# A change to a kernel

A Trainium2 kernel in raw Bass for eight cores. Each change is traced through the code before it is run; then its result is given, and at the end why.

## The inputs

From the reference program:

~~~python
D_MODEL = 1024
BATCH = 8
SEQ = 2048
DEPTH = 1
CHUNK = 64
Q_BLOCK = 128
N_MEM = 256
N_DIFF_HEADS = 4
DIFF_V_DIM = D_MODEL // 2 // N_DIFF_HEADS
DIFF_QK_DIM = DIFF_V_DIM // 2
N_FOX_HEADS = 4
FOX_HEAD_DIM = D_MODEL // 2 // N_FOX_HEADS
N_CROSS_HEADS = 4
CROSS_HEAD_DIM = D_MODEL // N_CROSS_HEADS
N_BUCKETS = 32
MAX_DISTANCE = 128
N_GROUPS = 4
EXPERTS_PER_GROUP = 4
N_EXPERTS = N_GROUPS * EXPERTS_PER_GROUP
TOP_K_IN_GROUP = 2
D_EXPERT = D_MODEL // 2
FORGET_BIAS_INIT = 2.0
EPS = 1e-6
NEG_INF = -1e30
DIFF_WIDTH = N_DIFF_HEADS * DIFF_V_DIM
FOX_WIDTH = N_FOX_HEADS * FOX_HEAD_DIM
MIX_WIDTH = DIFF_WIDTH + FOX_WIDTH
COL_SIZES = [
    N_DIFF_HEADS * 2 * DIFF_QK_DIM,
    N_DIFF_HEADS * 2 * DIFF_QK_DIM,
    DIFF_WIDTH,
    FOX_WIDTH,
    FOX_WIDTH,
    FOX_WIDTH,
    N_FOX_HEADS,
]
IN_COLS = sum(COL_SIZES)
SPLITS = [int(v) for v in np.cumsum(COL_SIZES)[:-1]]
def setup_inputs(seed: int = 0) -> dict:
    key = jax.random.key(seed)
    ks = iter(jax.random.split(key, 48))
    L, D = DEPTH, D_MODEL
    def nrm(shape, scale):
        return scale * jax.random.normal(next(ks), shape, jnp.float32)
    def gain(shape):
        return 1.0 + nrm(shape, 0.02)
    return {
        "x": nrm((BATCH, SEQ, D), 1.0),
        "mem": nrm((BATCH, N_MEM, D), 1.0),
        "rel_bias": nrm((N_BUCKETS, N_DIFF_HEADS), 0.5),
        "norm_mix_g": gain((L, D)),
        "w_in": nrm((L, D, IN_COLS), D ** -0.5),
        "b_forget": FORGET_BIAS_INIT + nrm((L, N_FOX_HEADS), 0.1),
        "diff_q_norm_g": gain((L, DIFF_QK_DIM)),
        "diff_k_norm_g": gain((L, DIFF_QK_DIM)),
        "diff_lambda_q1": nrm((L, DIFF_QK_DIM), 0.1),
        "diff_lambda_k1": nrm((L, DIFF_QK_DIM), 0.1),
        "diff_lambda_q2": nrm((L, DIFF_QK_DIM), 0.1),
        "diff_lambda_k2": nrm((L, DIFF_QK_DIM), 0.1),
        "diff_subln_g": gain((L, DIFF_V_DIM)),
        "fox_q_norm_g": gain((L, FOX_HEAD_DIM)),
        "fox_k_norm_g": gain((L, FOX_HEAD_DIM)),
        "fox_out_norm_g": gain((L, FOX_HEAD_DIM)),
        "w_out": nrm((L, MIX_WIDTH, D), MIX_WIDTH ** -0.5),
        "norm_cross_g": gain((L, D)),
        "norm_mem_g": gain((L, D)),
        "w_cq": nrm((L, D, D), D ** -0.5),
        "w_ckv": nrm((L, D, 2 * D), D ** -0.5),
        "cross_q_norm_g": gain((L, CROSS_HEAD_DIM)),
        "cross_k_norm_g": gain((L, CROSS_HEAD_DIM)),
        "w_co": nrm((L, D, D), D ** -0.5),
        "norm_ffn_g": gain((L, D)),
        "w_group_router": nrm((L, D, N_GROUPS), D ** -0.5),
        "b_group_router": nrm((L, N_GROUPS), 0.01),
        "w_expert_router": nrm((L, D, N_EXPERTS), D ** -0.5),
        "b_expert_router": nrm((L, N_EXPERTS), 0.01),
        "w_exp_gate": nrm((L, N_EXPERTS, D, D_EXPERT), D ** -0.5),
        "w_exp_up": nrm((L, N_EXPERTS, D, D_EXPERT), D ** -0.5),
        "w_exp_down": nrm((L, N_EXPERTS, D_EXPERT, D), D_EXPERT ** -0.5),
    }
~~~

## The kernel

This version passes the check below. Parts that the changes do not touch are left out, as marked.

~~~python
import math
from contextlib import ExitStack
import numpy as np
import concourse.bass as bass
import concourse.mybir as mybir
from concourse.bass_utils import run_bass_kernel_spmd
F32 = mybir.dt.float32
BF16 = mybir.dt.bfloat16
AF = mybir.ActivationFunctionType
ALU = mybir.AluOpType
AX = mybir.AxisListType
S = 2048
D = 1024
NT = 16
NEG = -30000.0
EPS = 1e-6
LAM_INIT = 0.8 - 0.6 * math.exp(0.0)
class Signal:
    def __init__(self, nc, name, counted):
        self.sem = nc.alloc_semaphore(name)
        self.name = name
        self.count = 0
        self.table = {}
        self.counted = counted
    def at(self, *event, by=1):
        self.count += by
        self.table[event] = self.count
        return self.sem
    def no(self, *event):
        if self.counted is None:
            return 0
        return self.counted[self.name][event]
    def all(self):
        if self.counted is None:
            return 0
        return max(self.counted[self.name].values())
class Stream:
    def __init__(self, engine):
        self.e = engine
        self.passed = {}
    def wait_ge(self, signal, value):
        if value > self.passed.get(signal.name, 0):
            self.passed[signal.name] = value
            self.e.wait_ge(signal.sem, value)
def _t5_bucket_np(rel):
    nb = 16
    max_exact = 8
    ret = (rel > 0).astype(np.int32) * nb
    n = np.abs(rel)
    nf = np.maximum(n, 1).astype(np.float32)
    large = max_exact + (np.log(nf / np.float32(max_exact)) / np.float32(math.log(128 / max_exact))
                         * np.float32(nb - max_exact)).astype(np.int32)
    large = np.minimum(large, nb - 1)
    return ret + np.where(n < max_exact, n, large)
B_ID, B_BLK, B_ONE, B_STRI, B_IOTA, B_MF, B_MD = (128 * i for i in range(7))
F_TRI, F_ONE = 0, 128
P_PP, P_LAM, P_BF, P_RT, P_C15, P_GAIN, P_RB = 0, 10, 266, 270, 290, 294, 550
P_W = 554
NSLOT, PER = 4, 12
NTILE = NSLOT * PER
R_IOTA, R_STRI, R_TOK, R_PRI, R_THR, R_LT, R_P = 0, 128, 256, 288, 292, 308, 564
R_W = 566
def _make_consts():
    p = np.arange(128)[:, None]
    f = np.arange(128)[None, :]
    ones = np.ones((128, 128), dtype=np.float32)
    half = np.concatenate([(p == f), ((p // 64) == (f // 64)), ones, (p < f), f * ones, np.where(p <= f, 0.0, NEG),
                           np.where((p >= 64) & (f < 64), NEG, 0.0)], axis=1).astype(np.float32)
    full = np.concatenate([(p <= f), ones], axis=1).astype(np.float32)
    line = np.zeros((32, 384), dtype=np.float32)
    line[_t5_bucket_np((127 - np.arange(384)).astype(np.int32)), np.arange(384)] = 1.0
    return half, full, line
def _make_route_consts():
    c = np.zeros((128, R_W), dtype=np.float32)
    p = np.arange(128)[:, None]
    c[:, R_IOTA:R_IOTA + 128] = np.arange(128)
    c[:, R_STRI:R_STRI + 128] = p < np.arange(128)
    c[:, R_TOK:R_TOK + 32] = np.arange(32) % 16
    c[:, R_PRI:R_PRI + 4] = 4 - np.arange(4)
    c[:, R_THR:R_THR + 16] = 128 * np.arange(16)
    c[:, R_LT:R_LT + 256] = (np.arange(16)[None, :] < np.arange(16)[:, None]).reshape(1, 256)
    c[:, R_P:R_P + 1] = p
    c[:, R_P + 1:R_P + 2] = p + 1
    return c
def moe_tiles():
    return [(slot * PER + pos, slot) for pos in range(PER) for slot in range(NSLOT) if slot * PER + pos < NTILE - 1]
def head_cols(H):
    if H < 4:
        return (H * 128, 512 + H * 128, 1024 + H * 128)
    h = H - 4
    return (1536 + h * 128, 2048 + h * 128, 2560 + h * 128)
PAIRS = [(4, 5), (6, 7), (0, 0), (1, 1), (2, 2), (3, 3)]
FOX = 2
STEPS = [(I, j) for I in range(4) for j in range(4 * I + 4)]
# ... lines 95 to 104 left out
    def head(f):
        return [("A", f, tg) for tg in range(4)]
    def memory(k):
        return [("mA", 2 * k), ("mA", 2 * k + 1)]
    def values(k):
        return [("mV", k, 0), ("mV", k, 1)]
    chunks = sum([head(f) for f in range(12)], []) + memory(0) + head(12) + head(13) + memory(1) + head(14) + values(0) + head(15) + values(1)
    after = {2: [("gate", 1)], 4: [("biasT",)], 8: [("split",)], 12: [("turnk", 0)], 14: [("turnk", 1)], 16: [("turnq", 0)], 18: [("turnq", 1)]}
    last = None
    for n, st in enumerate(chunks):
# ... lines 115 to 117 left out
        last = st if st[0] != "mV" else None
        walk += after.get(n, [])
    return walk
def attention_walk():
    steps = [(p, n) for p in range(6) for n in range(len(STEPS))]
    walk = []
    later = []
    ended = []
    last = None
    for k in range(len(steps) + 2):
        if k < len(steps):
            walk.append(("S",) + steps[k])
        if k >= 2:
            p, n = steps[k - 2]
            I, j = STEPS[n]
            if j == 0 and ended and ended[0] != last:
                walk.append(("T",) + ended.pop(0))
            walk.append(("AV", p, n))
            if j == 4 * I + 3:
                last = (p, I)
                walk.append(("O", p, I))
                later.append([4, "R", p, I])
                if I == 3:
# ... lines 141 to 151 left out
CONVERTS = [8, 30]
# ... lines 153 to 172 left out
def cross_walk():
    units = [(tg, h) for tg in range(4) for h in range(4)]
    walk = []
    for u in range(17):
        if u < 16:
            walk.append(("S",) + units[u])
        if u >= 1:
            walk.append(("AV",) + units[u - 1])
    return walk
def numbered(walk, kinds):
    return {st: k for k, st in enumerate([st for st in walk if st[0] in kinds])}
def build_program(counted=None):
    nc = bass.Bass("TRN2", target_bir_lowering=False)
    def din(name, shape):
        return nc.dram_tensor(name, list(shape), F32, kind="ExternalInput").ap()
# ... lines 188 to 204 left out
    out_d = nc.dram_tensor("out", [S, D], F32, kind="ExternalOutput").ap()
    wgu_d = nc.dram_tensor("wgu", [16 * 128, 8192], BF16, kind="Internal").ap()
    wdn_d = nc.dram_tensor("wdn", [16 * 128, 4096], BF16, kind="Internal").ap()
    y_d = nc.dram_tensor("yrows", [(NTILE - 1) * 128, D], F32, kind="Internal").ap()
    bt_d = nc.dram_tensor("btline", [128 * 1536], F32, kind="Internal").ap()
    h_d = nc.dram_tensor("hrows", [S, D], BF16, kind="Internal").ap()
    es = ExitStack()
    def sb(name, shape, dt=F32):
        return es.enter_context(nc.sbuf_tensor(name, list(shape), dt))
# ... lines 214 to 233 left out
    bta = sb("bt", [128, 2048], BF16)
# ... lines 235 to 241 left out
    ident, blk, ones = half[:, B_ID:B_ID + 128], half[:, B_BLK:B_BLK + 128], half[:, B_ONE:B_ONE + 128]
# ... lines 243 to 249 left out
    ET = [eta[:, 1024 * i:1024 * (i + 1)] for i in range(4)]
    wring = [wrall[:, 4096 * i:4096 * (i + 1)] for i in range(3)]
    wslot = [wrall[:, 1024 * i:1024 * (i + 1)] for i in range(12)]
    wcq = [wring[1][:, 0:2048], wring[1][:, 2048:4096], aux[:, 0:2048], aux[:, 2048:4096]]
    hT = mixT
    qT = big[:, 0:16384].rearrange("p (h s) -> p h s", s=S)
    kT = big[:, 16384:32768].rearrange("p (h s) -> p h s", s=S)
    vaug = big[:, 32768:49408].rearrange("p (t h w) -> p t h w", h=8, w=130)
    kaug, qaug = aux[:, 0:2048], aux[:, 2048:4096]
    oF = aux[:, 4096:6144].bitcast(F32)
    BTh, BTl = (bta[:, 1024 * i:1024 * (i + 1)].rearrange("p (h q) -> p h q", q=256) for i in range(2))
    memT = aux[:, 4096:6144].rearrange("p (c n) -> p c n", n=256)
    augk = aux[:, 6144:8192].rearrange("p (t n) -> p t n", n=128)
    augq = eta[:, 0:2048].rearrange("p (t n) -> p t n", n=128)
    wv = [big[:, 16384 + 4096 * i:16384 + 4096 * (i + 1)] for i in range(2)]
    xst = [big[:, 24576 + 2048 * i:24576 + 2048 * (i + 1)].bitcast(F32) for i in range(4)]
    BTf = big[:, 6144:8192].bitcast(F32).rearrange("p (h q) -> p h q", q=256)
    btl = big[:, 8192:8192 + 3072].bitcast(F32).rearrange("p (h v) -> p h v", v=384)
    rbB = rsa[0:32, 0:512].rearrange("p (h n) -> p h n", n=128)
    gB = bta[:].bitcast(F32)
# ... lines 270 to 274 left out
    psall = nc.alloc_psum_tensor("ps", [128, 4096], F32)
# ... lines 276 to 279 left out
    def pair(b):
        return psall[:, 512 * b:512 * (b + 2)].rearrange("p (c q) -> p c q", q=512)
    accAB = psall[:, 2048:3072].rearrange("p (c q) -> p c q", q=512)[:, :, 0:390].rearrange("p c (t w) -> p c t w", w=130)
    accC = ps[6][:, 0:260].rearrange("p (c w) -> p c w", w=130)
    def acc(c, t):
        return ps[4 + c][:, 130 * t:130 * t + 129] if t < 3 else ps[6][:, 130 * c:130 * c + 129]
# ... lines 286 to 292 left out
    NY = len(yb)
    xrow = [aux[:, 1024 * i:1024 * (i + 1)] for i in range(4)]
    hrow = ET + [vflat[:, 0:1024], vflat[:, 1024:2048]]
    NH = len(hrow)
# ... lines 297 to 305 left out
    RT = rsb[0]
    RU = rsb[1]
# ... lines 308 to 311 left out
    def signal(name):
        s = Signal(nc, name, counted)
        signals.append(s)
        return s
# ... lines 316 to 340 left out
    bias_done = signal("bias_done")
# ... lines 342 to 349 left out
    exp_done = signal("exp_done")
# ... lines 351 to 358 left out
    res_added = signal("res_added")
    cq_mm = signal("cq_mm")
    cq_sq = signal("cq_sq")
    cq_ss = signal("cq_ss")
    cq_rstd = signal("cq_rstd")
    cq_out = signal("cq_out")
    cs_mm = signal("cs_mm")
    cs_exp = signal("cs_exp")
    cv_mm = signal("cv_mm")
    cv_recip = signal("cv_recip")
    cv_out = signal("cv_out")
    route_mm = signal("route_mm")
    route_v = signal("route_v")
    route_a = signal("route_a")
    rank_mm = signal("rank_mm")
    table_mm = signal("table_mm")
    rows_zeroed = signal("rows_zeroed")
    rows_turned = signal("rows_turned")
    xT_done = signal("xT_done")
# ... lines 378 to 408 left out
    s_use = numbered(walk, ("S",))
# ... lines 410 to 415 left out
    def cq_bank(u):
        return 2 + 2 * (u % 2) if u < NT - 6 else 2 * ((u - (NT - 6)) % 3)
    cwalk = cross_walk()
    c_use = numbered(cwalk, ("S",))
    c_back = {k: st[1:] for st, k in c_use.items()}
    norms = [(0, t) for t in range(NT)] + [(1, t) for t in range(2)] + [(2, t) for t in range(NT)] + [(3, t) for t in range(NT)]
    norm_no = {st: n for n, st in enumerate(norms)}
    norm_dst = [hT, memT, hT2, hT2]
    def norm_row(stage, t):
        return xrow[t % 4] if stage == 3 else xn[norm_no[stage, t] % 2]
    def norm_src(stage, t):
        return xst[norm_no[stage, t] % 4] if stage < 2 else xres[:, t, :]
    def heads(p):
        return PAIRS[p] if p < FOX else PAIRS[p][:1]
    out_third = [2, 0]
    tiles = moe_tiles()
    n_sent = len(tiles)
    def bc4(ap2):
        return ap2.unsqueeze(2).broadcast_to([128, NT, 4])
    pri = rcst[:, R_PRI:R_PRI + 4].unsqueeze(1).broadcast_to([128, NT, 4])
    mg, eg, sel, m1 = (RT[:, 64 * i:64 * (i + 1)].rearrange("p (t g) -> p t g", g=4) for i in range(4))
    m2 = RT[:, 256:320].rearrange("p (t g) -> p t g", g=4)
# ... lines 438 to 443 left out
    def sp_program(sp):
        e = sp.e
        def load_rows(stage, t):
            n = norm_no[stage, t]
            if n >= 4:
                sp.wait_ge(row_scaled, row_scaled.no(*norms[n - 4]))
            src = x_d if stage == 0 else mem_d
            e.dma_start(out=xst[n % 4], in_=src[t * 128:(t + 1) * 128, :]).then_inc(got_x[n % 4].at(stage, t, by=16), 16)
        def load_gain(stage):
            e.dma_start(out=gains[stage], in_=norm_gain[stage].partition_broadcast(128)).then_inc(got_gain[stage].at(by=16), 16)
# ... lines 454 to 456 left out
        for t in range(2, 10):
            load_rows(0, t)
        sp.wait_ge(line_done, line_done.all())
        e.dma_start(out=bt_d.rearrange("(p r) -> p r", r=1536), in_=btl.rearrange("p h v -> p (h v)")).then_inc(line_stored.at(by=16), 16)
        for t in range(10, NT):
            load_rows(0, t)
        sp.wait_ge(line_stored, line_stored.all())
        for h in range(4):
            e.dma_start(out=BTf[:, h, :],
                        in_=bt_d[127:127 + 128 * 1535].rearrange("(p r) -> p r", r=1535)[:, 384 * h:384 * h + 256]).then_inc(got_bias.at(h, by=16), 16)
        load_gain(1)
        load_rows(1, 0)
        load_rows(1, 1)
        e.dma_start(out=rcst[:], in_=rcst_d[:, :]).then_inc(got_rcst.at(by=16), 16)
        sp.wait_ge(aug_turned, aug_turned.all())
        sp.wait_ge(proj_mm, proj_mm.all())
        load_gain(2)
        for p in range(6):
            sp.wait_ge(score_mm, score_mm.no(p, len(STEPS) - 1))
            if p == 5:
                load_gain(3)
            for H in heads(p):
                for t in (H, H + 8):
                    e.dma_start(out=xres[:, t, :], in_=x_d[t * 128:(t + 1) * 128, :]).then_inc(got_xres[t].at(by=16), 16)
        for t in range(NT):
            sp.wait_ge(row_scaled, row_scaled.no(3, t))
            e.dma_start(out=h_d[t * 128:(t + 1) * 128, :], in_=xrow[t % 4]).then_inc(row_stored[t % 4].at(t, by=16), 16)
        for i, (a, slot) in enumerate(tiles):
            sp.wait_ge(y_lower, y_lower.no(i))
            sp.wait_ge(y_upper, y_upper.no(i))
            e.dma_start(out=y_d[a * 128:(a + 1) * 128, :], in_=yb[i % NY]).then_inc(sent[i % NY].at(i, by=16), 16)
        sp.wait_ge(out_stored, out_stored.all())
    def pool_program(po):
        e = po.e
        def load_f(f):
            if f >= 12:
                po.wait_ge(proj_mm, proj_mm.no("A", f - 12, 3))
            e.dma_start(out=wslot[f % 12], in_=wqk_d[f]).then_inc(got_f[f % 12].at(f, by=16), 16)
        def load_third(k, src, what):
            e.dma_start(out=wring[k], in_=src).then_inc(got_third[k].at(*what, by=16), 16)
        def convert(n):
            ex, k = divmod(n, 3)
            dst = wgu_d[ex * 128:(ex + 1) * 128, k * 4096:(k + 1) * 4096] if k < 2 else wdn_d[ex * 128:(ex + 1) * 128, :]
            e.dma_start(out=dst, in_=w_exp_d[ex][:, k * 4096:(k + 1) * 4096]).then_inc(converted.at(n, by=16), 16)
        e.dma_start(out=half[:], in_=half_d[:, :]).then_inc(got_half.at(by=16), 16)
        e.dma_start(out=wv[0], in_=wvp_d[0]).then_inc(got_wv[0].at(by=16), 16)
# ... lines 503 to 534 left out
                convert(done)
                done += 1
            if f == 13:
                po.wait_ge(proj_mm, proj_mm.no("mA", 3))
                load_third(2, w_out_d[0], ("out", 0))
        load_third(0, w_out_d[1], ("out", 1))
        po.wait_ge(proj_mm, proj_mm.all())
        for h in range(2):
            e.dma_start(out=wcq[h], in_=w_cq_d[h]).then_inc(got_cq[h].at(by=16), 16)
        for st in walk:
            if st[0] == "AV":
                pace = st
            elif st[0] == "convert":
                po.wait_ge(value_mm, value_mm.no(pace[1], pace[2]))
                convert(st[1])
                if pace[1] == FOX and got_cq[2].count == 0:
                    for h in range(2, 4):
                        e.dma_start(out=wcq[h], in_=w_cq_d[h]).then_inc(got_cq[h].at(by=16), 16)
        for st in qwalk:
            if st[0] == "res":
# ... lines 555 to 564 left out
        def load_gu(i):
            a, slot = tiles[i]
            e.indirect_dma_start(out=wgu[slot], out_offset=None, in_=wgu_d, in_offset=bass.IndirectOffsetOnAxis(ap=idxw[:, a:a + 1], axis=0),
                                 bounds_check=last_weight, oob_is_err=False).then_inc(got_gu[slot].at(i, by=16), 16)
        def load_dn(i):
            a, slot = tiles[i]
            e.indirect_dma_start(out=wdn[slot], out_offset=None, in_=wdn_d, in_offset=bass.IndirectOffsetOnAxis(ap=idxw[:, a:a + 1], axis=0),
                                 bounds_check=last_weight, oob_is_err=False).then_inc(got_dn[slot].at(i, by=16), 16)
        def gather(i):
            a, _ = tiles[i]
            if i >= NH:
                po.wait_ge(rows_turned, rows_turned.no(i - NH))
            e.indirect_dma_start(out=hrow[i % NH], out_offset=None, in_=h_d, in_offset=bass.IndirectOffsetOnAxis(ap=idxt[:, a:a + 1], axis=0),
                                 bounds_check=last_token, oob_is_err=False).then_inc(got_rows[i % NH].at(i, by=16), 16)
        po.wait_ge(row_turned, row_turned.all())
        po.wait_ge(row_ss, row_ss.all())
# ... lines 581 to 617 left out
        for t in range(NT):
            if t >= 4:
                po.wait_ge(tail_added, tail_added.no(t - 4, 1))
            for k in range(2):
                e.indirect_dma_start(out=tail[2 * (t % 4) + k], out_offset=None, in_=y_d,
                                     in_offset=bass.IndirectOffsetOnAxis(ap=idxy[:, 16 * k + t:16 * k + t + 1], axis=0),
                                     bounds_check=last_y, oob_is_err=False).then_inc(got_tail[t % 4].at(t, k, by=16), 16)
    def pe_program(pe):
        e = pe.e
        def turn(stage, t):
            n = norm_no[stage, t]
            b = n % 2
            pe.wait_ge(row_scaled, row_scaled.no(stage, t))
            if stage == 2 and t >= 1:
                pe.wait_ge(col_stored, col_stored.no(*norms[n - 1]))
            elif n >= 2:
                pe.wait_ge(col_stored, col_stored.no(*norms[n - 2]))
            for c in range(8):
                i = e.transpose(out=psb[7 if stage == 2 else 6 + b][:, c * 128:(c + 1) * 128], in_=norm_row(stage, t)[:, c * 128:(c + 1) * 128], identity=ident)
            i.then_inc(row_turned.at(stage, t), 1)
        def wait_bank(st):
            u = p_use[st]
            if 2 <= u < 4:
                pe.wait_ge(line_done, line_done.all())
            elif u >= 4:
                b = p_back[u - 4]
                if b[0] == "V":
                    pe.wait_ge(v_out, v_out.no(*b[1:]))
                else:
                    pe.wait_ge(proj_out, proj_out.no(b))
            return ps[u % 4]
        flf = fl[:].rearrange("p t h -> p (t h)")
        pe.wait_ge(got_half, got_half.all())
        for st in start:
# ... lines 652 to 745 left out
        pe.wait_ge(aug_done, aug_done.all())
        pe.wait_ge(bias_done, bias_done.all())
        for st in walk:
            if st[0] == "S":
                _, p, n = st
                I, j = STEPS[n]
                i0 = max(4 * I, j)
                nb = 4 * I + 4 - i0
                ncol = nb * 128
                k = s_use[st]
                if k >= 2:
                    pe.wait_ge(exp_done, exp_done.no(*s_back[k - 2][1:]))
                dst = psS[k % 2]
                keys, cols = slice(j * 128, (j + 1) * 128), slice(i0 * 128, i0 * 128 + ncol)
                if p >= FOX:
                    near = max(0, min(nb, 2 - (i0 - j)))
                    for c in range(2):
                        rows = slice(64 * c, 64 * c + 64)
                        i = e.matmul(dst[:, c, 0:ncol], lhsT=kT[rows, PAIRS[p][0], keys], rhs=qT[rows, PAIRS[p][0], cols], start=True, stop=(near == 0))
                    if near:
                        off = (i0 - j) * 128
                        for part in (BTh, BTl):
                            for c in range(2):
                                i = e.matmul(dst[:, c, 0:near * 128], lhsT=ident, rhs=part[:, PAIRS[p][0], off:off + near * 128], start=False, stop=(part is BTl))
                else:
                    for c, H in enumerate(PAIRS[p]):
                        e.matmul(dst[:, c, 0:ncol], lhsT=kT[:, H, keys], rhs=qT[:, H, cols], start=True, stop=False)
                    for c, H in enumerate(PAIRS[p]):
                        r0 = 32 * (H - 4)
                        i = e.matmul(dst[:, c, 0:ncol], lhsT=kaug[r0:r0 + 32, keys], rhs=qaug[r0:r0 + 32, cols], start=False, stop=(i0 != j))
                    if i0 == j:
                        for c in range(2):
                            i = e.matmul(dst[:, c, 0:128], lhsT=ident, rhs=maskf, start=False, stop=True)
                i.then_inc(score_mm.at(p, n), 1)
            elif st[0] == "AV":
                _, p, n = st
                I, j = STEPS[n]
                i0 = max(4 * I, j)
                pe.wait_ge(exp_done, exp_done.no(p, n))
                g = group_no[p, I]
                et = ET[s_use["S", p, n] % 4].rearrange("p (c q) -> p c q", q=512)
                for t in range(i0 - 4 * I, 4):
                    i = 4 * I + t
                    if j == 0 and g >= 1 and t in (0, 3):
                        pe.wait_ge(acc_out, acc_out.no(*groups[g - 1], t))
                    for c in range(2):
                        m = e.matmul(acc(c, t), lhsT=et[:, c, (i - i0) * 128:(i - i0 + 1) * 128], rhs=vaug[:, j, PAIRS[p][c], 0:129],
                                     start=(j == 0 and (t == 0 or (t == 3 and c == 0))), stop=(j == i and (t == 2 or (t == 3 and c == 1))))
# ... lines 794 to 802 left out
        def residual(which, t, hf):
            u = t * 2 + hf
            third = out_third[hf]
            ring = 2 if which == 0 else 3
            if u < 2:
                pe.wait_ge(got_third[third], got_third[third].no("out" if which == 0 else "co", hf))
            if u >= ring:
                pe.wait_ge(res_added, res_added.no(which, (u - ring) // 2, (u - ring) % 2))
            wsl = wring[third].rearrange("p (c n) -> p c n", n=512)
            for c in range(8):
                i = e.matmul(ps[u % ring], lhsT=mixT[:, c, t * 128:(t + 1) * 128], rhs=wsl[:, c, :], start=(c == 0), stop=(c == 7))
            i.then_inc(res_mm.at(which, t, hf), 1)
        pe.wait_ge(mixed, mixed.all())
        pe.wait_ge(acc_out, acc_out.all())
        for st in qwalk:
# ... lines 818 to 850 left out
        for st in cwalk:
# ... lines 852 to 890 left out
        pe.wait_ge(res_added, res_added.all())
        pe.wait_ge(route_v, route_v.no("mask"))
        e.matmul(ps[1][:, 0:272], lhsT=stri, rhs=maskb, start=True, stop=False)
        for t in range(NT):
# ... lines 895 to 905 left out
        def turn_rows(i):
            pe.wait_ge(got_rows[i % NH], got_rows[i % NH].no(i))
            if i >= 1:
                pe.wait_ge(xT_done, xT_done.no(i - 1))
            for c in range(8):
                m = e.transpose(out=psb[6][:, c * 128:(c + 1) * 128], in_=hrow[i % NH][:, c * 128:(c + 1) * 128], identity=ident)
            m.then_inc(rows_turned.at(i), 1)
# ... lines 913 to 951 left out
    def act_program(ac):
        e = ac.e
        def rows(stage, t):
            n = norm_no[stage, t]
            if stage < 2:
# ... lines 957 to 961 left out
            total, root = (sm[:, 2 * (n % 4) + i:2 * (n % 4) + i + 1] for i in range(2))
            e.activation(out=junk, in_=norm_src(stage, t), func=AF.Square, accum_out=total).then_inc(row_ss.at(stage, t), 1)
            ac.wait_ge(row_ss, row_ss.no(stage, t))
            e.activation(out=root, in_=total, func=AF.Ln, scale=1.0 / D, bias=EPS).then_inc(row_rstd.at("ln", stage, t), 1)
            ac.wait_ge(row_rstd, row_rstd.no("ln", stage, t))
            e.activation(out=root, in_=root, func=AF.Exp, scale=-0.5).then_inc(row_rstd.at(stage, t), 1)
        flf = fl[:].rearrange("p t h -> p (t h)")
        first = [(st[1], st[2]) for st in start if st[0] == "row"]
# ... lines 970 to 975 left out
        for st in start:
            if st[0] == "row":
                if ahead:
                    rows(*ahead.pop(0))
            elif st[0] == "bias":
                ac.wait_ge(made_lam, made_lam.no("sums"))
                e.activation(out=lams[:, 2:4], in_=lams[:, 0:2], func=AF.Exp).then_inc(lam_exp.at(), 1)
            elif st[0] == "V":
                _, t, hf = st
                ac.wait_ge(proj_mm, proj_mm.no(*st))
                e.activation(out=vaug[:, t, 4 * hf:4 * hf + 4, 0:128], in_=ps[p_use[st] % 4].rearrange("p (h n) -> p h n", n=128),
                             func=AF.Copy).then_inc(v_out.at(t, hf), 1)
            elif st[0] == "gate" and st[1] == 0:
                ac.wait_ge(gate_pre, gate_pre.all())
                e.activation(out=flf, in_=flf, func=AF.Exp, scale=-1.0).then_inc(gate_log.at("exp"), 1)
                ac.wait_ge(gate_log, gate_log.no("exp"))
                e.activation(out=flf, in_=flf, func=AF.Ln, bias=1.0).then_inc(gate_log.at("log"), 1)
            elif st[0] in ("A", "mA"):
                q = q_use[st]
                ac.wait_ge(proj_mm, proj_mm.no(*st))
                if q >= 2:
                    ac.wait_ge(ss_mm, ss_mm.no(q_back[q - 2]))
                e.activation(out=sqb[q % 2], in_=ps[p_use[st] % 4], func=AF.Square).then_inc(sq_done.at(st), 1)
            elif st[0] == "B":
                a = st[1]
# ... lines 1001 to 1008 left out
                rs = rsb[q % 2][:, 0:cols]
                e.activation(out=rs, in_=ps[5 + 2 * (q % 2)][:, 0:cols], func=AF.Ln, scale=1.0 / width, bias=EPS).then_inc(rstd.at("ln", a), 1)
                ac.wait_ge(rstd, rstd.no("ln", a))
                e.activation(out=rs, in_=rs, func=AF.Exp, scale=-0.5).then_inc(rstd.at(a), 1)
        ac.wait_ge(aug_turned, aug_turned.all())
        for st in walk:
            if st[0] == "S":
# ... lines 1016 to 1022 left out
                et = ET[k % 4].rearrange("p (c q) -> p c q", q=512)
                e.activation(out=et[:, :, 0:ncol], in_=psS[k % 2][:, :, 0:ncol], func=AF.Exp).then_inc(exp_done.at(p, n), 1)
            elif st[0] == "R":
                _, p, I = st
# ... lines 1027 to 1029 left out
                if g >= 1:
                    b = groups[g - 1]
                    ac.wait_ge(on_done, on_done.no(*b))
                e.activation(out=hss[:, 8:8 + 4 * nh], in_=hss[:, 0:4 * nh], func=AF.Ln, scale=1.0 / 128, bias=EPS).then_inc(head_root.at("ln", p, I), 1)
                ac.wait_ge(head_root, head_root.no("ln", p, I))
                e.activation(out=hss[:, 8:8 + 4 * nh], in_=hss[:, 8:8 + 4 * nh], func=AF.Exp, scale=-0.5).then_inc(head_root.at(p, I), 1)
        for st in qwalk:
            if st[0] == "row":
                rows(2, st[1])
            elif st[0] == "qS":
# ... lines 1040 to 1042 left out
                if u >= 1:
                    ac.wait_ge(cq_ss, cq_ss.no(*cq_back[u - 1]))
                e.activation(out=sqa[:].rearrange("p (b n) -> p b n", n=512), in_=pair(cq_bank(u)), func=AF.Square).then_inc(cq_sq.at(tg, h), 1)
            elif st[0] == "qB":
                _, tg, h = st
                u = cq_use["qA", tg, h]
                ac.wait_ge(cq_ss, cq_ss.no(tg, h))
                if u >= 2:
                    ac.wait_ge(cq_out, cq_out.no(*cq_back[u - 2]))
                e.activation(out=rsb[u % 2], in_=ps[6], func=AF.Ln, scale=1.0 / 256, bias=EPS).then_inc(cq_rstd.at("ln", tg, h), 1)
                ac.wait_ge(cq_rstd, cq_rstd.no("ln", tg, h))
                e.activation(out=rsb[u % 2], in_=rsb[u % 2], func=AF.Exp, scale=-0.5).then_inc(cq_rstd.at(tg, h), 1)
        ac.wait_ge(row_turned, row_turned.no(2, NT - 1))
        ac.wait_ge(cq_out, cq_out.all())
        for st in cwalk:
            if st[0] == "S":
# ... lines 1059 to 1061 left out
                if u >= 4:
                    ac.wait_ge(cv_mm, cv_mm.no(*c_back[u - 4]))
                e.activation(out=ET[u % 4].rearrange("p (m n) -> p m n", n=512), in_=pair(0), func=AF.Exp).then_inc(cs_exp.at(tg, h), 1)
            elif st[0] == "AV":
                _, tg, h = st
                u = c_use["S", tg, h]
                ac.wait_ge(cv_mm, cv_mm.no(tg, h))
                if u >= 2:
                    ac.wait_ge(cv_out, cv_out.no(*c_back[u - 2]))
                e.activation(out=rsb[u % 2], in_=ps[4 + 3 * (u % 2)], func=AF.Ln).then_inc(cv_recip.at("ln", tg, h), 1)
                ac.wait_ge(cv_recip, cv_recip.no("ln", tg, h))
                e.activation(out=rsb[u % 2], in_=rsb[u % 2], func=AF.Exp, scale=-1.0).then_inc(cv_recip.at(tg, h), 1)
        for t in range(NT):
            rows(3, t)
        ac.wait_ge(route_v, route_v.no("eg"))
        e.activation(out=eg, in_=eg, func=AF.Exp).then_inc(route_a.at("eg"), 1)
        ac.wait_ge(route_v, route_v.no("dd"))
        e.activation(out=e2, in_=dd, func=AF.Exp).then_inc(route_a.at("e2"), 1)
        ac.wait_ge(route_v, route_v.no("A"))
        e.activation(out=V1[:, :, 0:NTILE], in_=A1, func=AF.Copy, scale=rcst[:, R_P + 1:R_P + 2]).then_inc(route_a.at("VP"), 1)
        def store_xT(i):
            ac.wait_ge(rows_turned, rows_turned.no(i))
            if i >= 2:
                ac.wait_ge(gu_mm, gu_mm.no(i - 2, 1))
            e.activation(out=xTb[i % 2], in_=psb[6].rearrange("p (c n) -> p c n", n=128), func=AF.Copy).then_inc(xT_done.at(i), 1)
        ac.wait_ge(route_v, route_v.all())
        store_xT(0)
        for i in range(n_sent + 1):
            if i < n_sent:
                ac.wait_ge(gu_mm, gu_mm.no(i, 0))
                if i >= 2:
                    ac.wait_ge(a_done, a_done.no(i - 2))
                e.activation(out=sil[i % 2], in_=ps[i % 2][:], func=AF.Silu).then_inc(silu_done.at(i), 1)
                if i + 1 < n_sent:
                    store_xT(i + 1)
            if i >= 1:
                ac.wait_ge(down_mm, down_mm.no(i - 1, 0))
                if i - 1 >= NY:
                    ac.wait_ge(sent[(i - 1) % NY], sent[(i - 1) % NY].no(i - 1 - NY))
                e.activation(out=yb[(i - 1) % NY][:, 0:512], in_=ps[4][:], func=AF.Copy).then_inc(y_lower.at(i - 1), 1)
        for t in range(NT):
            ac.wait_ge(tail_added, tail_added.no(t, 1))
            e.dma_start(out=out_d[t * 128:(t + 1) * 128, :], in_=xres[:, t, :]).then_inc(out_stored.at(t, by=16), 16)
    def dve_program(dv):
        e = dv.e
        def scale_row(stage, t):
            n = norm_no[stage, t]
            dv.wait_ge(got_gain[stage], got_gain[stage].all())
            if n >= 2:
                dv.wait_ge(row_turned, row_turned.no(*norms[n - 2]))
            if stage == 3 and t >= 4:
                dv.wait_ge(row_stored[t % 4], row_stored[t % 4].no(t - 4))
            root = sm[:, 2 * (n % 4) + 1:2 * (n % 4) + 2]
            dv.wait_ge(row_rstd, row_rstd.no(stage, t))
            e.scalar_tensor_tensor(out=norm_row(stage, t), in0=norm_src(stage, t), scalar=root, in1=gains[stage],
                                   op0=ALU.mult, op1=ALU.mult).then_inc(row_scaled.at(stage, t), 1)
        def store_cols(stage, t):
            b = 1 if stage == 2 else norm_no[stage, t] % 2
            dv.wait_ge(row_turned, row_turned.no(stage, t))
            e.tensor_copy(out=norm_dst[stage][:, :, t * 128:(t + 1) * 128],
                          in_=psb[6 + b].rearrange("p (c n) -> p c n", n=128)).then_inc(col_stored.at(stage, t), 1)
        def parameters():
            dv.wait_ge(got_par, got_par.all())
            e.tensor_copy(out=rbB, in_=par[0:32, P_RB:P_RB + 4].unsqueeze(2).broadcast_to([32, 4, 128])).then_inc(made_lam.at("rbB"), 1)
            for lo, hi, f in ((0, 1, 64 ** -0.5), (2, 3, 128 ** -0.5), (6, 8, 256 ** -0.5)):
                e.tensor_scalar(out=pp[:, lo:hi], in0=pp[:, lo:hi], scalar1=f, scalar2=None, op0=ALU.mult).then_inc(made_lam.at("pp", lo), 1)
            e.tensor_scalar(out=gfree[0], in0=gfree[0], scalar1=1.0 - LAM_INIT, scalar2=None, op0=ALU.mult).then_inc(made_lam.at("gain"), 1)
            for k in range(2):
                e.tensor_tensor(out=lamw[:, 2 * k, :], in0=lamw[:, 2 * k, :], in1=lamw[:, 2 * k + 1, :], op=ALU.mult).then_inc(made_lam.at("prod", k), 1)
            dv.wait_ge(made_lam, made_lam.no("prod", 1))
            e.reduce_sum(out=lams[:, 0:1], in_=lamw[:, 0, :], axis=AX.X).then_inc(made_lam.at("sum0"), 1)
            e.reduce_sum(out=lams[:, 1:2], in_=lamw[:, 2, :], axis=AX.X).then_inc(made_lam.at("sums"), 1)
        def split_decay():
# ... lines 1135 to 1138 left out
            for r in range(3):
                e.tensor_copy(out=k4[:, :, :, r], in_=cumL[:]).then_inc(aug_set.at("part", r), 1)
                dv.wait_ge(aug_set, aug_set.no("part", r))
                if r < 2:
                    e.tensor_tensor(out=cumL[:], in0=cumL[:], in1=k4[:, :, :, r], op=ALU.subtract).then_inc(aug_set.at("rest", r), 1)
                    dv.wait_ge(aug_set, aug_set.no("rest", r))
            for r in range(3):
                e.tensor_scalar(out=q4[:, :, :, 3 + r], in0=k4[:, :, :, r], scalar1=-1.0, scalar2=None, op0=ALU.mult).then_inc(aug_set.at("minus", r), 1)
        for st in start:
# ... lines 1148 to 1151 left out
            elif st[0] == "bias":
# ... lines 1153 to 1156 left out
                dv.wait_ge(lam_exp, lam_exp.all())
                e.tensor_tensor(out=lams[:, 4:5], in0=lams[:, 2:3], in1=lams[:, 3:4], op=ALU.subtract).then_inc(made_lam.at("diff"), 1)
                dv.wait_ge(made_lam, made_lam.no("diff"))
                e.tensor_scalar(out=lams[:, 5:6], in0=lams[:, 4:5], scalar1=-1.0, scalar2=-LAM_INIT, op0=ALU.mult, op1=ALU.add).then_inc(made_lam.at("lam"), 1)
            elif st[0] == "biasT":
                dv.wait_ge(got_bias, got_bias.all())
                for h in range(4):
                    e.tensor_scalar(out=BTf[:, h, :], in0=BTf[:, h, :], scalar1=par[:, P_C15 + h:P_C15 + h + 1], scalar2=None, op0=ALU.subtract).then_inc(bias_done.at("far", h), 1)
                dv.wait_ge(bias_done, bias_done.no("far", 3))
                e.tensor_tensor(out=BTf[:, :, 0:128], in0=BTf[:, :, 0:128], in1=maskd.unsqueeze(1).broadcast_to([128, 4, 128]), op=ALU.add).then_inc(bias_done.at("mask"), 1)
                dv.wait_ge(bias_done, bias_done.no("mask"))
                e.tensor_copy(out=BTh, in_=BTf).then_inc(bias_done.at("high"), 1)
                dv.wait_ge(bias_done, bias_done.no("high"))
                e.tensor_tensor(out=BTl, in0=BTf, in1=BTh, op=ALU.subtract).then_inc(bias_done.at("low"), 1)
            elif st[0] == "gate" and st[1] == 0:
                dv.wait_ge(gate_mm, gate_mm.no("logit"))
                e.tensor_tensor(out=fl[:], in0=ps[4][:, 0:64].rearrange("p (t h) -> p t h", h=4),
                                in1=par[:, P_BF:P_BF + 4].unsqueeze(1).broadcast_to([128, NT, 4]), op=ALU.add).then_inc(gate_pre.at(), 1)
            elif st[0] == "gate" and st[1] == 1:
                dv.wait_ge(gate_mm, gate_mm.no("cum"))
                e.tensor_copy(out=cumL[:].rearrange("p t h -> p (t h)"), in_=ps[4][:, 64:128]).then_inc(gate_sum.at("cum"), 1)
            elif st[0] == "split":
                split_decay()
# ... lines 1180 to 1204 left out
        for st in walk:
            if st[0] == "O":
                _, p, I = st
                g = (p, I)
                def after(what):
                    dv.wait_ge(head_v, head_v.no(g, what))
                nh = len(heads(p))
                r4 = rcp[:].rearrange("p (c t) -> p c t", t=4)
                dv.wait_ge(value_mm, value_mm.no(p, STEPS.index((I, 4 * I + 3))))
                e.reciprocal(out=r4[:, :, 0:3], in_=accAB[:, :, :, 128]).then_inc(head_v.at(g, "r0"), 1)
                e.reciprocal(out=r4[:, :, 3], in_=accC[:, :, 128]).then_inc(head_v.at(g, "r"), 1)
# ... lines 1216 to 1244 left out
        def add_residual(which, t, hf):
            u = t * 2 + hf
            dv.wait_ge(got_xres[t], got_xres[t].all())
            dv.wait_ge(res_mm, res_mm.no(which, t, hf))
            xr = xres[:, t, hf * 512:(hf + 1) * 512]
            e.tensor_tensor(out=xr, in0=ps[u % (2 if which == 0 else 3)], in1=xr, op=ALU.add).then_inc(res_added.at(which, t, hf), 1)
        for st in qwalk:
# ... lines 1252 to 1267 left out
        for st in cwalk:
            if st[0] == "AV":
# ... lines 1270 to 1272 left out
                e.tensor_tensor(out=mixT[:, 2 * h:2 * h + 2, tg * 512:(tg + 1) * 512], in0=pair(2 + 3 * (u % 2)),
                                in1=rsb[u % 2].unsqueeze(1).broadcast_to([128, 2, 512]), op=ALU.mult).then_inc(cv_out.at(tg, h), 1)
        for t in range(NT + 2):
            if t < NT:
# ... lines 1277 to 1286 left out
        def after(what):
            dv.wait_ge(route_v, route_v.no(what))
        def first_of_max(mask, values, top, what):
            e.tensor_reduce(out=top, in_=values, axis=AX.X, op=ALU.max).then_inc(route_v.at(what, "max"), 1)
            dv.wait_ge(route_v, route_v.no(what, "max"))
            e.tensor_tensor(out=mask, in0=values, in1=bc4(top), op=ALU.is_equal).then_inc(route_v.at(what, "eq"), 1)
            dv.wait_ge(route_v, route_v.no(what, "eq"))
            e.tensor_tensor(out=mask, in0=mask, in1=pri, op=ALU.mult).then_inc(route_v.at(what, "pri"), 1)
            dv.wait_ge(route_v, route_v.no(what, "pri"))
            e.tensor_reduce(out=tmp1, in_=mask, axis=AX.X, op=ALU.max).then_inc(route_v.at(what, "best"), 1)
            dv.wait_ge(route_v, route_v.no(what, "best"))
            e.tensor_tensor(out=mask, in0=mask, in1=bc4(tmp1), op=ALU.is_equal).then_inc(route_v.at(what), 1)
# ... lines 1299 to 1320 left out
        e.tensor_tensor(out=maskb[:, 0:256].rearrange("p (t e) -> p t e", e=16), in0=M12[:, 0], in1=M12[:, 1], op=ALU.add).then_inc(route_v.at("mask"), 1)
# ... lines 1322 to 1432 left out
_CACHE = {}
def _rows(w, n):
    return w.reshape(8, 128, n).transpose(1, 0, 2).reshape(128, 8 * n)
def kernel(**inputs):
# ... lines 1437 to 1446 left out
    par[:, 0] = np.tile(p["diff_q_norm_g"], 2)
    par[:, 1] = np.tile(p["diff_k_norm_g"], 2)
# ... lines 1449 to 1484 left out
~~~

## The check

Each version is built for the chip and then run in the instruction-level simulator with its race detector on. The run must end, and the outputs must be finite and agree with the reference within bounds. A version can fail by a data race, a semaphore race, a deadlock, NaN or inf, wrong values, a read of memory that it has not written, or a refusal by the build. The simulator fills memory that was never written with NaN and refuses most reads of bytes that still belong to an earlier tile. The race detector takes semaphore waits and drains, with what follows from them, as order. Queue order serves between TensorE's matmuls and transposes, except in the row-tile case below; on another engine it does not order a compute instruction's write after an earlier compute instruction's read, whatever the distance. It also counts as data races, when nothing orders them, two engines on one PSUM bank and 32-partition quadrant, reads included; two matmuls from different row tiles of one tiling mode into one bank and quadrant; and two Pool instructions in which different Q7 cores both read or both write the same 16 partitions, the cores being counted from each operand's start partition. A wait on an engine's compute instruction covers its earlier compute instructions. Most reads of SBUF or PSUM bytes last written under another tensor's name are refused, padding included.

## Change 1, to the kernel above

~~~diff
--- before.py
+++ after.py
@@ -124,11 +124,11 @@
     later = []
     ended = []
     last = None
-    for k in range(len(steps) + 2):
+    for k in range(len(steps) + 3):
         if k < len(steps):
             walk.append(("S",) + steps[k])
-        if k >= 2:
-            p, n = steps[k - 2]
+        if k >= 3:
+            p, n = steps[k - 3]
             I, j = STEPS[n]
             if j == 0 and ended and ended[0] != last:
                 walk.append(("T",) + ended.pop(0))
@@ -257,7 +257,7 @@
     vaug = big[:, 32768:49408].rearrange("p (t h w) -> p t h w", h=8, w=130)
     kaug, qaug = aux[:, 0:2048], aux[:, 2048:4096]
     oF = aux[:, 4096:6144].bitcast(F32)
-    BTh, BTl = (bta[:, 1024 * i:1024 * (i + 1)].rearrange("p (h q) -> p h q", q=256) for i in range(2))
+    eB = bta[:].bitcast(F32).rearrange("p (h q) -> p h q", q=256)
     memT = aux[:, 4096:6144].rearrange("p (c n) -> p c n", n=256)
     augk = aux[:, 6144:8192].rearrange("p (t n) -> p t n", n=128)
     augq = eta[:, 0:2048].rearrange("p (t n) -> p t n", n=128)
@@ -365,6 +365,8 @@
     cs_mm = signal("cs_mm")
     cs_exp = signal("cs_exp")
     cv_mm = signal("cv_mm")
+    bias_exp = signal("bias_exp")
+    near_done = signal("near_done")
     cv_recip = signal("cv_recip")
     cv_out = signal("cv_out")
     route_mm = signal("route_mm")
@@ -425,6 +427,11 @@
         return xrow[t % 4] if stage == 3 else xn[norm_no[stage, t] % 2]
     def norm_src(stage, t):
         return xst[norm_no[stage, t] % 4] if stage < 2 else xres[:, t, :]
+    def near_cols(p, n):
+        I, j = STEPS[n]
+        i0 = max(4 * I, j)
+        near = max(0, min(4 * I + 4 - i0, 2 - (i0 - j))) if p >= FOX else 0
+        return 128 * near, 128 * (i0 - j)
     def heads(p):
         return PAIRS[p] if p < FOX else PAIRS[p][:1]
     out_third = [2, 0]
@@ -474,6 +481,7 @@
         for p in range(6):
             sp.wait_ge(score_mm, score_mm.no(p, len(STEPS) - 1))
             if p == 5:
+                sp.wait_ge(near_done, near_done.all())
                 load_gain(3)
             for H in heads(p):
                 for t in (H, H + 8):
@@ -541,8 +549,17 @@
         po.wait_ge(proj_mm, proj_mm.all())
         for h in range(2):
             e.dma_start(out=wcq[h], in_=w_cq_d[h]).then_inc(got_cq[h].at(by=16), 16)
+        po.wait_ge(bias_exp, bias_exp.all())
         for st in walk:
-            if st[0] == "AV":
+            if st[0] == "S":
+                _, p, n = st
+                cols, off = near_cols(p, n)
+                if cols:
+                    near = ET[s_use[st] % 4].rearrange("p (c q) -> p c q", q=512)[:, :, 0:cols]
+                    po.wait_ge(exp_done, exp_done.no(p, n))
+                    e.tensor_tensor(out=near, in0=near, in1=eB[:, PAIRS[p][0], off:off + cols].unsqueeze(1).broadcast_to([128, 2, cols]),
+                                    op=ALU.mult).then_inc(near_done.at(p, n), 1)
+            elif st[0] == "AV":
                 pace = st
             elif st[0] == "convert":
                 po.wait_ge(value_mm, value_mm.no(pace[1], pace[2]))
@@ -758,15 +775,9 @@
                 dst = psS[k % 2]
                 keys, cols = slice(j * 128, (j + 1) * 128), slice(i0 * 128, i0 * 128 + ncol)
                 if p >= FOX:
-                    near = max(0, min(nb, 2 - (i0 - j)))
                     for c in range(2):
                         rows = slice(64 * c, 64 * c + 64)
-                        i = e.matmul(dst[:, c, 0:ncol], lhsT=kT[rows, PAIRS[p][0], keys], rhs=qT[rows, PAIRS[p][0], cols], start=True, stop=(near == 0))
-                    if near:
-                        off = (i0 - j) * 128
-                        for part in (BTh, BTl):
-                            for c in range(2):
-                                i = e.matmul(dst[:, c, 0:near * 128], lhsT=ident, rhs=part[:, PAIRS[p][0], off:off + near * 128], start=False, stop=(part is BTl))
+                        i = e.matmul(dst[:, c, 0:ncol], lhsT=kT[rows, PAIRS[p][0], keys], rhs=qT[rows, PAIRS[p][0], cols], start=True, stop=True)
                 else:
                     for c, H in enumerate(PAIRS[p]):
                         e.matmul(dst[:, c, 0:ncol], lhsT=kT[:, H, keys], rhs=qT[:, H, cols], start=True, stop=False)
@@ -781,7 +792,10 @@
                 _, p, n = st
                 I, j = STEPS[n]
                 i0 = max(4 * I, j)
-                pe.wait_ge(exp_done, exp_done.no(p, n))
+                if near_cols(p, n)[0]:
+                    pe.wait_ge(near_done, near_done.no(p, n))
+                else:
+                    pe.wait_ge(exp_done, exp_done.no(p, n))
                 g = group_no[p, I]
                 et = ET[s_use["S", p, n] % 4].rearrange("p (c q) -> p c q", q=512)
                 for t in range(i0 - 4 * I, 4):
@@ -985,6 +999,9 @@
                 ac.wait_ge(proj_mm, proj_mm.no(*st))
                 e.activation(out=vaug[:, t, 4 * hf:4 * hf + 4, 0:128], in_=ps[p_use[st] % 4].rearrange("p (h n) -> p h n", n=128),
                              func=AF.Copy).then_inc(v_out.at(t, hf), 1)
+            elif st[0] == "biasT":
+                ac.wait_ge(bias_done, bias_done.no("mask"))
+                e.activation(out=eB, in_=BTf, func=AF.Exp).then_inc(bias_exp.at(), 1)
             elif st[0] == "gate" and st[1] == 0:
                 ac.wait_ge(gate_pre, gate_pre.all())
                 e.activation(out=flf, in_=flf, func=AF.Exp, scale=-1.0).then_inc(gate_log.at("exp"), 1)
@@ -1164,10 +1181,6 @@
                     e.tensor_scalar(out=BTf[:, h, :], in0=BTf[:, h, :], scalar1=par[:, P_C15 + h:P_C15 + h + 1], scalar2=None, op0=ALU.subtract).then_inc(bias_done.at("far", h), 1)
                 dv.wait_ge(bias_done, bias_done.no("far", 3))
                 e.tensor_tensor(out=BTf[:, :, 0:128], in0=BTf[:, :, 0:128], in1=maskd.unsqueeze(1).broadcast_to([128, 4, 128]), op=ALU.add).then_inc(bias_done.at("mask"), 1)
-                dv.wait_ge(bias_done, bias_done.no("mask"))
-                e.tensor_copy(out=BTh, in_=BTf).then_inc(bias_done.at("high"), 1)
-                dv.wait_ge(bias_done, bias_done.no("high"))
-                e.tensor_tensor(out=BTl, in0=BTf, in1=BTh, op=ALU.subtract).then_inc(bias_done.at("low"), 1)
             elif st[0] == "gate" and st[1] == 0:
                 dv.wait_ge(gate_mm, gate_mm.no("logit"))
                 e.tensor_tensor(out=fl[:], in0=ps[4][:, 0:64].rearrange("p (t h) -> p t h", h=4),
~~~

### Trace

1. The diff, in order.
 - `attention_walk`: AV now trails S by three steps instead of two.
 - `BTh, BTl` (bf16 halves of `bta`) become `eB`, the same 4096 bytes per partition viewed as fp32 [4, 256].
 - New signals are `bias_exp` and `near_done`; new helper is `near_cols`.
 - SP waits `near_done.all()` before `load_gain(3)`.
 - Pool waits `bias_exp`, then multiplies ET columns by `eB` in place.
 - PE drops the ident matmuls and sets `stop=True`; AV waits `near_done` or `exp_done`.
 - ACT gains a "biasT" step, Exp of `BTf` into `eB`.
 - DVE loses the "high" and "low" steps.

2. Lag against the ET ring. There are four slots, `ET[k % 4]`. For k=0,1,2 only S is emitted; at k=3 the walk has S3, AV0; at k=4 it has S4, AV1. Exp 4 reuses slot 0, so it needs AV0, which stands at k=3, before S4. A middle trip: S100 needs AV96, emitted at k=99. There are 6*40=240 steps, since `STEPS` has 4+8+12+16=40; the loop runs k=0..242 and the last AV is 239. The ACT wait on the old slot reader is in a left-out line (1016 to 1022). A lag of three still places that reader earlier in the walk, so the ring is just deep enough.

3. PSUM under the new lag. `psS[k % 2]` is guarded by `pe.wait_ge(exp_done, exp_done.no(*s_back[k - 2][1:]))`, which is independent of AV. Exp(k-2) needs at most AV(k-6), issued earlier on PE. The accumulators keep their `acc_out` wait at j==0. The flags also hold: for p >= FOX each c has one matmul with `start=True, stop=True` into its own bank (`psS` has step 512 fp32, one 2 KiB bank). Row tiles 0..63 and 64..127 go to different banks c=0 and c=1, as before. The removed ident matmuls were the only further members of that group.

4. `near_cols` by hand. I=0, j=0: i0=0, nb=4, near=2, giving 256 columns at offset 0. j=3: i0=3, nb=1, near=1, giving 128 at 0. I=1, j=3: i0=4, near=1, giving 128 at offset 128. j=2: i0-j=2, near=0. I=3, j=15: 128 at 0. These are the removed lines' sizes and offsets, always within ncol. Both c receive `PAIRS[p][0]`, the same head as before, and pairs below FOX give 0.

5. Do the values survive? Previously it was exp(s + b + mask), now exp(s)·exp(b + mask). Masked entries give exp(about -30000)=0. Unmasked exp(s) is finite, because q and k are normalised over 64 dims and the parameters carry a factor `64 ** -0.5`, leaving |s| near 8 and exp near 3000. Zero times that is zero. The far bias is subtracted, so columns outside near need a factor of 1, which they get untouched. The product is rounded to bf16 once more, and numerator and the `128` column denominator use the same rounded weights. No infinity or sizeable error arises.

6. Is `eB` written before Pool reads it? ACT writes all 4x256 after `bias_done.no("mask")`. The DVE "far" writes precede the mask instruction, and a wait on an engine's compute instruction covers its earlier compute ones, so columns 128:256 are covered too. Pool then holds `po.wait_ge(bias_exp, bias_exp.all())`. The bytes are under the name `bta` throughout.

7. The moved read of `BTf` is the sharper question. `BTf` is `big[:, 6144:8192]`, exactly `qT` head 3. DVE used to read it itself; now ACT does, and DVE has no wait on `bias_exp`. Could the projection output of head 3 overwrite it first? That output must use `rs`, which ACT makes in its "B" step (`rstd.at(a)`), after `biasT` in the same walk, since an output before `biasT` would have destroyed `BTf` before its use. A wait on that `rstd` covers ACT's earlier Exp of `BTf`. The DVE output lines (1180 to 1204) are left out, but that data dependence requires the ACT result, so the read is ordered.

8. Can ACT's new wait hang the start? ACT stops at `biasT` until DVE has done the mask. DVE needs `got_bias`, and SP must first pass `load_rows(0, 15)`, which waits `row_scaled` for row 11. Those come from DVE work before `biasT`, fed by ACT rows which run ahead (`ahead.pop(0)`). Nothing printed makes DVE need a later ACT step before `biasT`. The exact order in `start_walk` is left out. `bias_done.all()` now equals the mask count, so PE's wait is satisfiable.

9. Pool operands. The multiply reads SBUF bf16 and fp32 and writes SBUF bf16, as [128,2,cols] with a zero-step source. The Trainium skill's GPSIMD page has core k serving its own 16 partitions; all operands start at partition 0, so no two cores share partitions. The skill bars GPSIMD from PSUM, and none is touched. In-place reading and writing use the same pattern.

10. Data order around ET. Pool waits `exp_done.no(p, n)`, writes, increments; PE waits `near_done.no(p, n)`. The far columns, written only by ACT, reach PE through Pool's wait. The next Exp into the slot follows AV on PE, hence follows Pool.

11. Pool's waits against a cycle: multiply k waits Exp k, which needs score k and AV(k-4). AV(k-4) needs multiply k-4, earlier on Pool. A convert standing before S(k) waits a `pace` of at most AV(k-4), also earlier on PE. At S(239) the same holds. Every dependency points backward along the walk. Where converts, R and T land is in the left-out part of `attention_walk`; R and T are followed by ACT and PE in the same order.

12. `gB` shares `bta` with `eB`. SP's gain DMA at p=5 would overwrite a factor Pool still reads after `score_mm`; `sp.wait_ge(near_done, near_done.all())` closes that. Pool's multiplies do not depend on SP's later work. An earlier gain in `gB`, if any, would be read by DVE before the mask instruction, which ACT awaits.

13. The aux overlay: `wcq[2]`, `wcq[3]` overwrite `kaug`, `qaug` after `value_mm` of pair 2 (`pace[1] == FOX`). All scores of pairs 0 and 1 precede that AV in PE order, with a longer lead now. `near_done` is incremented by Pool compute alone and `bias_exp` once by ACT, so no wait can be met by a foreign increment.

14. Weighing: no printed line yields a fault. The riskiest new access is ACT's read of `BTf` against the later `qT` head 3 write, closed by `rstd` from ACT's "B" step, `e.activation(out=rs, in_=rs, func=AF.Exp, scale=-0.5).then_inc(rstd.at(a), 1)`. Next is `eB` against `load_gain(3)`, closed by the new SP wait. The left-out walk lines are the residual doubt. The forecast is a pass.

Verdict before the run: it passes the check (chance of passing: 82 in 100).

### Result

The version passed the check.

## Why change 1 passed

A near version failed with a data race:

~~~text
RaceCondition: Single-core race (core 0)
WRITE(bt) without proper synchronization with prior op READ(bt) which is Pool instruction #151, but this WRITE is only synchronized with Pool instructions through #149. The current op is SDMA packets on HWDGE queue of SP (qSPDynamicHW) engines 0,1,2,3,4,5,6,7,8,9,10,11,12,13,14,15 (#41 on engine 0).
Prior Instruction I-560 :  PL TensorTensor out=[dt.bfloat16@et_set+1024:[[4096, 128], [512, 2], [1, 256]]] in=[dt.bfloat16@et_set+1024:[[4096, 128], [512, 2], [1, 256]], dt.float32@bt_set+768:[[1024, 128], [0, 2], [1, 256]]] op=AluOpType.mult  update:S[near_done]++1
[cut]
~~~

From that version to this one:

~~~diff
--- before.py
+++ after.py
@@ -482,4 +482,5 @@
             sp.wait_ge(score_mm, score_mm.no(p, len(STEPS) - 1))
             if p == 5:
+                sp.wait_ge(near_done, near_done.all())
                 load_gain(3)
             for H in heads(p):
~~~

The easiest place to break is `bta`, which `eB` and `gB` share. Pool now reads `eB` from it in the last four of attention's six pairs, while SP later has `load_gain(3)` write `gB` there. At p=5 SP has waited only `score_mm.no(p, len(STEPS) - 1)`, which is S(5,39). With the lag of three, PE has issued AV only through n=35 before that score, so its `near_done` waits reach the multiply of n=35 and no further. Multiplies 36 to 39 may still be reading.

The near version's message says this: SP's WRITE(bt) is ordered with Pool only "through #149", while the read is #151. That read has `et_set+1024` (slot 1), `bt_set+768` (head 3) and 256 columns, which fits n=37: step 237, 237 % 4 = 1, head 3, offset 0. By that count #149 is likely n=35. The only line that differs is `sp.wait_ge(near_done, near_done.all())`. It waits for all 76 multiplies (19 in each of four pairs), and Pool's increments do not depend on this SP load, so it adds no cycle there.

The deciding rule comes from the check: semaphore waits and what follows from them count as order. That a score is done implies nothing about the later Pool reads.

The trace in hindsight. The forecast was right. Step 12 decided it: it set `gB` over `eB`, saw that Pool may read after `score_mm`, and closed it with the new SP wait, the very line whose absence failed the near version. Step 14 ranked the `BTf` read above this one; the near run shows the `bt` overlay to be the one that line guards. Steps 2 and 10 rested on the left-out ACT guard of the ET slots, steps 7 and 8 on left-out DVE output lines and `start_walk`, and step 11 on the left-out part of `attention_walk`. The pass settles these doubts for the simulator only; a chip run is not run.

To carry over. When a buffer's reader moves from one engine to another and a later DMA reuses its bytes, check that the DMA is ordered behind the new reader's last instruction by semaphore waits or drains and what follows from them (here by a wait on the new reader's own semaphore), and count how far the old wait covers that reader's last instructions.
